# A change to a kernel

A Trainium2 kernel in raw Bass. Each change is traced through the code before it is run; then its result is given, and at the end why.

## The inputs

From the reference program:

~~~python
D_MODEL = 1024
BATCH = 1
SEQ = 512
DEPTH = 2
GRID_W = 64
CTX_LEN = 256
POOL_W = 256
POOL_WINDOWS = (2, 4, 8, 16)
POOL_GROUP = POOL_W // len(POOL_WINDOWS)
CONV_W = 256
CONV_K = 31
DIFF_W = 256
DIFF_HEADS = 4
DIFF_DH = DIFF_W // (2 * DIFF_HEADS)
NA_W = 256
NA_HEADS = 4
NA_DH = NA_W // NA_HEADS
NA_ROWS = 8
NA_COLS = 16
D_MIX = POOL_W + CONV_W + DIFF_W + NA_W
D_FF = 2816
N_MOD = 9
ROPE_BASE = 10000.0
EPS = 1e-6
LN_EPS = 1e-5
Q_BLOCK = 128
NEG_INF = -1e30
OFF_POOL = 0
OFF_CONV = OFF_POOL + POOL_W
OFF_DIFF = OFF_CONV + 2 * CONV_W
OFF_NA = OFF_DIFF + 3 * DIFF_W
D_IN = OFF_NA + 3 * NA_W
kernel_name = "hybrid_parallel_mixer_dit_block"
_drawn_inputs = setup_inputs
def setup_inputs(seed: int = 0) -> dict:
    key = jax.random.key(seed)
    ks = jax.random.split(key, 23)
    nrm = lambda k, shape, s: jax.random.normal(k, shape, jnp.float32) * s
    L, D = DEPTH, D_MODEL
    return {
        'x': nrm(ks[0], (BATCH, SEQ, D), 1.0),
        'c': nrm(ks[1], (BATCH, D), 1.0),
        'ctx': nrm(ks[2], (BATCH, CTX_LEN, D), 1.0),
        'c_ctx': nrm(ks[3], (D,), 1.0),
        'w_mod': nrm(ks[4], (L, D, N_MOD * D), 0.5 * D ** -0.5),
        'b_mod': nrm(ks[5], (L, N_MOD * D), 0.02),
        'g_norm': 1.0 + nrm(ks[6], (L, 3, D), 0.1),
        'ffn_in': nrm(ks[7], (L, 2, D, 2 * D_FF), D ** -0.5),
        'ffn_out': nrm(ks[8], (L, 2, D_FF, D), D_FF ** -0.5),
        'w_in': nrm(ks[9], (L, D, D_IN), D ** -0.5),
        'w_out': nrm(ks[10], (L, D_MIX, D), D_MIX ** -0.5),
        'pool_w': nrm(ks[11], (L, len(POOL_WINDOWS), POOL_GROUP, POOL_GROUP), POOL_GROUP ** -0.5),
        'pool_scale': 1.0 + nrm(ks[12], (L, POOL_W), 0.1),
        'conv_dw': nrm(ks[13], (L, CONV_K, CONV_W), CONV_K ** -0.5),
        'conv_dw_b': nrm(ks[14], (L, CONV_W), 0.02),
        'conv_ln_g': 1.0 + nrm(ks[15], (L, CONV_W), 0.1),
        'conv_ln_b': nrm(ks[16], (L, CONV_W), 0.02),
        'conv_pw': nrm(ks[17], (L, CONV_W, CONV_W), CONV_W ** -0.5),
        'conv_pw_b': nrm(ks[18], (L, CONV_W), 0.02),
        'diff_lambda': nrm(ks[19], (L, 4, DIFF_DH), 0.1),
        'diff_subln_g': 1.0 + nrm(ks[20], (L, 2 * DIFF_DH), 0.1),
        'na_rpb': nrm(ks[21], (L, NA_HEADS, 2 * NA_ROWS - 1, 2 * NA_COLS - 1), 0.1),
        'g_final': 1.0 + nrm(ks[22], (D,), 0.1),
    }
def setup_inputs(seed=0):
    import zlib
    import numpy as np
    out = dict(_drawn_inputs(seed))
    spreads = {}
    factors = {'pool_scale': 2.944,
     'conv_dw_b': 8.0,
     'conv_ln_g': 3.703,
     'conv_ln_b': 23.158,
     'conv_pw_b': 8.0,
     'diff_lambda': 5.851,
     'diff_subln_g': 3.66,
     'na_rpb': 45.157}
    for name, (base, spread) in spreads.items():
        noise = np.random.default_rng([zlib.crc32(name.encode()), seed]).standard_normal(out[name].shape)
        drawn = base * np.exp(spread * noise) if base else spread * noise
        out[name] = jnp.asarray(drawn.astype(out[name].dtype))
    for name, factor in factors.items():
        out[name] = (out[name] * factor).astype(out[name].dtype)
    return out
~~~

## The kernel

This version passes the check below. Parts that the changes do not touch are left out, as marked.

~~~python
import math
import numpy as np
import concourse.bass as bass
from concourse import mybir
F32 = mybir.dt.float32
F32R = mybir.dt.float32r
ALU = mybir.AluOpType
ACT = mybir.ActivationFunctionType
AX_X = mybir.AxisListType.X
P = 128
D = 1024
LAYERS = 2
LAT = 512
CTX = 256
TOK = LAT + CTX
# ... lines 16 to 36 left out
LAG = (4, 5)
# ... lines 38 to 57 left out
class Phase:
    def __init__(self, name, layer, half, group, pairs, kc, tokens, first):
        self.name, self.layer, self.half, self.group = name, layer, half, group
        self.pairs, self.kc, self.tokens, self.first = pairs, kc, tokens, first
        self.next_kc = 0
        self.after_norm = name == "mix_in" or name == "up" and group == 0
def plan_phases():
    out, unit = [], 0
    def add(name, layer, half, group, pairs, kc, tokens):
        nonlocal unit
        p = Phase(name, layer, half, group, pairs, kc, tokens, unit)
# ... lines 69 to 72 left out
    for layer in range(LAYERS):
        last = layer == LAYERS - 1
        for half in range(2):
            tokens = LAT if last and half == 1 else TOK
            for group in range(2):
                add("up", layer, half, group, FG, DC, tokens)
                add("down", layer, half, group, DC // 2, FG, tokens)
# ... lines 80 to 92 left out
def segments(p, mods):
    end = mods + p.after_norm
    out = [(0, 1, mods > 0 and not p.after_norm)]
    if end >= p.pairs - 1:
        out.append((1, p.pairs - 1, True))
    elif end > 1:
        out += [(1, end, True), (end, p.pairs - 1, False)]
    else:
        out.append((1, p.pairs - 1, False))
    return out + [(p.pairs - 1, p.pairs, end >= p.pairs)]
def attention_steps(with_ctx):
    out = []
    for pair in range(HEADS // 2):
        for t, c in [((0, 1), False), ((2, 3), False)] + [((0, 1), True)] * with_ctx:
            out += [("na", 2 * pair + odd, t, c, odd and t[0] == (0 if with_ctx else 2) and c == with_ctx) for odd in range(2)]
    for h in range(HEADS):
        tiles = [(t, False) for t in range(LAT // P)] + [(t, True) for t in range(CTX // P)] * with_ctx
        out += [("diff", h, (t,), c, n == len(tiles) - 1) for n, (t, c) in enumerate(tiles)]
    return out
def turned_at(steps, k):
    if 2 <= k < len(steps) + 2 and steps[k - 2][0] == "na":
        return k - 2
    if 3 <= k < len(steps) + 3 and steps[k - 3][0] == "diff":
# ... lines 116 to 126 left out
def value_jobs(with_ctx):
    jobs, at = [], 0
    for pair in range(HEADS // 2):
        for part in range(na_steps(with_ctx)):
            at += 2
            first = at + 2
            if not jobs:
                jobs.append(("na", pair, part, first + 1, 1))
            else:
                jobs.append(("na", pair, part, first, 1 if part == 2 else 2))
    for h in range(HEADS):
        at += LAT // P + with_ctx * (CTX // P)
        jobs.append(("diff", h, 0, at + 3, 3 + with_ctx if h < HEADS - 1 else 1))
    return jobs
def jobs_by(with_ctx, k):
    return sum(first + n <= k for *_, first, n in value_jobs(with_ctx))
def jobs_before(layer):
    return sum(len(value_jobs(n < LAYERS - 1)) for n in range(layer))
# ... lines 145 to 149 left out
SEMAPHORES = [
# ... lines 151 to 161 left out
    "scores", "neg_max", "exp", "stat", "sums_inverted", "probs", "half_scaled", "first_scaled", "na_hi", "na_lo", "turned", "probs_t", "pv", "head_out",
# ... lines 163 to 166 left out
        self.engine, self.sems, self.n = engine, sems, {}
    def wait(self, name, more=1):
# ... lines 169 to 175 left out
def trunk(nc, xT, cond, w_mod, b_mod, gains, g_final, w_up, w_down, w_in, w_out, pool_w, conv_pw,
          conv_vec, conv_taps, lam_in, subln, rpb, consts, rope, pool_inv, masks, out):
    sems = {name: nc.alloc_semaphore(name) for name in SEMAPHORES}
    cursor = [((nc.sbuf_base + 31) // 32) * 32]
    def place(name, shape, dtype=F32, at=None):
# ... lines 181 to 211 left out
    ones_r = place("ones_r", [P, P], F32R)
    ones = ones_r[:, :].bitcast(F32)
# ... lines 214 to 287 left out
    ps = nc.alloc_psum_tensor("ps", [P, 8 * 512], F32)
    slot = [ps[:, 0:1024], ps[:, 1024:2048]]
    turn = ps[:, 2048:3072]
    outs = ps[:, 3072:4096]
    roots = [turn[:, 0:LAT // 4], turn[:, LAT // 4:LAT // 2]]
    first_roots = [roots[0], outs[:, 1024 - LAT // 8:1024]]
    spread = [turn[:, LAT:2 * LAT], turn[:, LAT // 2:LAT]]
    mod_ps = outs[:, 0:2 * MOD_COLS // QUAD]
    mod_turn = outs[:, 2 * MOD_COLS:4 * MOD_COLS].rearrange("p (t c) -> p t c", t=2)
    first_ps = outs[:, 0:2 * MOD_COLS]
    first_out = [outs[:, 512 + 8 * j:520 + 8 * j].rearrange("p (w c t) -> p w c t", w=2, t=2) for j in range(MOD_FIRST // 2)]
    slot_free = ["slot_free0", "slot_free1"]
    raw_loaded = ["raw_loaded0", "raw_loaded1"]
    def probs_of(steps, k, s):
        j = k - sum(step[0] == "na" for step in steps)
# ... lines 303 to 311 left out
    def of_unit(s, tokens, flat):
        if flat or tokens < TOK:
            return slot[s][:, 0:tokens]
        return slot[s].rearrange("p (b c) -> p b c", b=2)[:, :, 0:EVEN]
# ... lines 316 to 337 left out
    def scores_before(layer):
        return sum(2 * len(attention_steps(n < LAYERS - 1)) for n in range(layer))
    def diff_scores(layer):
        return 2 * sum(s[0] == "diff" for s in attention_steps(layer < LAYERS - 1))
    def na_scores(layer):
        return 2 * HEADS * na_steps(layer < LAYERS - 1)
    def turned_before(layer):
        return sum(sum(len(s[2]) for s in attention_steps(n < LAYERS - 1)) for n in range(layer))
    with nc.Block() as block:
        @block.sync
        def _(sp):
            def load(dst, src, name="inputs"):
                sp.dma_start(dst, src).then_inc(sems[name], 16)
            def source(p, i, s):
                if p.name == "up":
                    return w_up[p.layer, p.half, p.group * FG + i, s]
                if p.name == "down":
                    return w_down[p.layer, p.half, p.group, 2 * i + s]
# ... lines 356 to 415 left out
            for half, (a, b, _) in enumerate(halves(LAT)):
# ... lines 417 to 421 left out
        def _(pool):
# ... lines 423 to 445 left out
            def mixer(layer, mods_before):
# ... lines 447 to 459 left out
                def step(instruction):
# ... lines 461 to 464 left out
                for c, inv in enumerate((act_buf, hid_buf)):
                    pool.wait_ge(sems[slot_free[c]], unit_pairs(layer, "mix_in") + POOL_U // 2 + 1)
                    u = z[:, POOL_U + c, :]
                    step(pool.memset(pool_a[:, :], 0.0))
                    step(pool.memset(pool_b[:, :], 0.0))
                    for a, b, at in parts:
                        step(pool.tensor_copy(pool_a[:, at:at + b - a], u[:, a:b]))
                    n = parts[-1][2] + parts[-1][1] - parts[-1][0] + PPAD
                    step(pool.tensor_tensor(pool_b[:, 1:n], pool_a[:, 0:n - 1], pool_a[:, 1:n], ALU.add))
                    if c == 0:
                        step(pool.tensor_tensor(pool_a[DH:P, 1:n - 1], pool_b[DH:P, 0:n - 2], pool_b[DH:P, 2:n], ALU.add))
                        halves = (pool_b, pool_a)
                    else:
                        step(pool.tensor_tensor(pool_a[:, 1:n - 1], pool_b[:, 0:n - 2], pool_b[:, 2:n], ALU.add))
                        step(pool.tensor_tensor(pool_b[:, 2:n - 2], pool_a[:, 0:n - 4], pool_a[:, 4:n], ALU.add))
                        step(pool.tensor_tensor(pool_a[DH:P, 4:n - 4], pool_b[DH:P, 0:n - 8], pool_b[DH:P, 8:n], ALU.add))
                        halves = (pool_b, pool_a)
                    for g, buf in enumerate(halves):
                        rows = slice(DH * g, DH * g + DH)
                        for a, b, at in parts:
                            step(pool.tensor_tensor(inv[rows, a:b], buf[rows, at:at + b - a], inv[rows, a:b], ALU.mult))
# ... lines 486 to 494 left out
                def mask_band(h, row):
                    if row == 1:
                        t.wait("band_step")
                    m = mask[:, row:row + 1, :].to_broadcast([P, RPB_R - 1, GRID_W])
# ... lines 499 to 514 left out
                for k, (kind, h, tiles, ctx, last) in enumerate(steps):
# ... lines 516 to 532 left out
                    factor = nrsum[:, e - 1:e] if kind == "diff" else rsum[:, e:e + 1]
                    factor = factor.to_broadcast([P, keys.stop - keys.start])
                    probs = probs_of(steps, k, 1)
                    pool.tensor_tensor(probs[:, keys], probs[:, keys], factor, ALU.mult).then_inc(sems["half_scaled"], 1)
                    if kind == "diff":
# ... lines 538 to 544 left out
            for n_phase, (p, (b0, n)) in enumerate(zip(PHASES, MOD_PLAN)):
# ... lines 546 to 553 left out
                if p.name == "mix_out" or p.name == "down" and p.group == 1:
# ... lines 555 to 558 left out
        def _(act):
# ... lines 560 to 564 left out
                act.wait_ge(sems["unit_done"], 2 * i + (p.first + s + 1))
# ... lines 566 to 571 left out
            def root(tokens, half, sums=roots):
                a, b, _ = halves(tokens)[half]
# ... lines 574 to 604 left out
            def first_y():
                (a0, b0, _), (a1, b1, _) = halves(TOK)
# ... lines 607 to 638 left out
            def up(p, mods):
# ... lines 640 to 646 left out
                    act.wait_ge(sems["unit_done"], 2 * i + (p.first + 1))
# ... lines 648 to 651 left out
                    act.wait_ge(sems["slot_free1"], i + (pair0 + 1))
                    act.activation(h_hi[:, i, 0:n], hid_buf[:, 0:n], ACT.Copy).then_inc(sems["hidden_hi"], 1)
                act.wait_ge(sems["y_lo"], y_made[0])
                for a, b, _ in segments(p, mods):
# ... lines 656 to 661 left out
            def down(p, mods, squares):
# ... lines 663 to 672 left out
                for a, b, _ in segments(p, mods):
# ... lines 674 to 680 left out
            def down_last(p, norm):
                i, s0 = p.pairs - 1, ssq_made[0]
                (a0, b0, _), (a1, b1, _) = halves(p.tokens)
# ... lines 684 to 709 left out
            def mix_in(p):
# ... lines 711 to 717 left out
                def conv_root():
                    t.wait("conv_var")
                    act.activation(conv_quad[:, 0:n // 4], outs[:, 0:n // 4], ACT.Sqrt, bias=eps_t[:, 1:2], scale=1.0 / W).then_inc(sems["conv_sqrt"], 1)
# ... lines 721 to 731 left out
                        act.wait_ge(sems["unit_done"], 2 * i + (p.first + s + 1))
# ... lines 733 to 748 left out
            def mixer(layer):
# ... lines 750 to 759 left out
                def pool_scale():
                    for c in range(WC):
                        t.wait("pool_mm")
                        act.activation(z[:, POOL_U + c, 0:n], (turn, outs)[c][:, 0:n], ACT.Identity,
                                       scale=cvecs[:, layer, 4, c:c + 1]).then_inc(sems["pool_out"], 1)
                def conv_bias(c):
                    t.wait("conv_pw")
                    act.activation(z[:, CONV_A + 2 * c, 0:n], outs[:, 0:n], ACT.Identity,
# ... lines 768 to 773 left out
                jobs = value_jobs(with_ctx)
                norm_at = None
                copied_at, done = {}, {}
                for n_job, (kind, h, part, first, n_iter) in enumerate(jobs):
                    c = 6 + h if kind == "na" else 4 + h // 2
                    copied_at = {at: chunk for at, chunk in copied_at.items() if chunk != c}
                    copied_at[first + n_iter - 1] = c
                    done[c] = n_job + 1
                def copy_out(c):
                    act.wait_ge(sems["pv"], jobs_before(layer) + done[c])
                    act.activation(mixed[c][:, 0:n], outs[:, 0:n], ACT.Copy).then_inc(sems["head_out"], 1)
                def exponentials(k, s):
                    kind, h, tiles, ctx, _ = steps[k]
                    keys = slice(LAT, TOK) if ctx else slice(0, TOK)
                    t.wait("neg_max")
                    free = k - 4 if k >= 4 and steps[k - 4][0] == "diff" else k - 2
                    if free >= 0 and (kind == "na" or steps[free][0] == "na" or free == k - 4):
# ... lines 791 to 793 left out
                    act.activation(probs_of(steps, k, s)[:, keys], slot[s][:, keys], ACT.Exp, bias=nmax[:, e:e + 1],
                                   accum_out=esum[:, e:e + 1]).then_inc(sems["exp"], 1)
                def copy_probs(k, q):
                    kind, h, tiles, ctx, last = steps[turned_at(steps, k)]
# ... lines 798 to 807 left out
                for k in range(len(steps) + 4):
# ... lines 809 to 849 left out
                    if copy_chunk is not None and copy_chunk != MIX_ORDER[-1]:
                        copy_out(copy_chunk)
                        if copy_chunk < 6:
                            t.wait("head_out")
                            act.activation(act_buf[:, 0:n], mixed[copy_chunk][:, 0:n], ACT.Square).then_inc(sems["head_sq"], 1)
                            norm_at = k + 1
                        else:
                            t.skip("head_out")
# ... lines 858 to 861 left out
                for n_made, m in enumerate(MIX_ORDER):
                    if n_made == DC // 2:
                        copy_out(MIX_ORDER[-1])
                        t.wait("head_out")
# ... lines 866 to 873 left out
            for p, (b0, mods) in zip(PHASES, MOD_PLAN):
                if p.name == "up":
                    up(p, mods)
                elif p.name == "down":
                    down(p, mods, squares=p.group == 1)
                    if p.group == 1:
# ... lines 880 to 887 left out
        def _(dve):
# ... lines 889 to 917 left out
            def mod_finish(b):
                dve.wait_ge(sems["mod_sum"], b - (MOD_FIRST - 1))
                dve.tensor_tensor(mod_diag[:, :, :], mod_ps.rearrange("p (n a) -> p n a", a=P // QUAD),
                                  quad_of[:, :].rearrange("p (n a) -> p n a", n=1).to_broadcast([P, 4, P // QUAD]),
# ... lines 922 to 925 left out
                dve.tensor_tensor(mod_vec[:, :, bass.ds(2 * b, 2)], mod_out[:, :].rearrange("p (t c) -> p t c", t=2),
                                  mod_bias[:, :, bass.ds(2 * b, 2)].to_broadcast([P, 2, 2]),
# ... lines 928 to 934 left out
            def invert_root(tokens, half):
                a, b, _ = halves(tokens)[half]
# ... lines 937 to 987 left out
                    dve.wait_ge(sems["unit_done"], 2 * i + (p.first + 2))
# ... lines 989 to 995 left out
                                      ALU.mult).then_inc(sems["slot_free1"], 1)
# ... lines 997 to 1008 left out
            def down(p, b0, mods, squares, gate):
# ... lines 1010 to 1013 left out
                if p.group == 0:
# ... lines 1015 to 1017 left out
                def body(i, ahead, with_mod, first):
                    if with_mod:
                        mod_block(b0 + i)
                    for s in range(2):
                        dve.wait_ge(sems["unit_done"], 2 * i + (p.first + s + 1))
                        for k, lo, hi, at in ((0, 0, EVEN, 0), (0, EVEN, LAT, LAT), (1, LAT, TOK, 2 * LAT - EVEN)) if n == TOK else ((0, 0, LAT, 0),):
                            ins = dve.scalar_tensor_tensor(x[:, 2 * i + s, lo:hi], slot[s][:, at:at + hi - lo],
# ... lines 1025 to 1043 left out
            def final_half(half):
                a, b, _ = halves(LAT)[half]
# ... lines 1046 to 1049 left out
            def down_last(p, b0, mods, norm):
# ... lines 1051 to 1056 left out
                def update(s, half):
# ... lines 1058 to 1060 left out
                    return dve.scalar_tensor_tensor(x[:, m, lo:hi], slot[s][:, at:at + hi - lo], gates[:, k, m:m + 1], x[:, m, lo:hi],
                                                    ALU.mult, ALU.add)
                def add_square(half):
                    lo, hi, _ = parts[half]
# ... lines 1065 to 1068 left out
                    dve.wait_ge(sems["unit_done"], 2 * i + p.first + s + 1)
# ... lines 1070 to 1104 left out
            def mix_in(p):
# ... lines 1106 to 1111 left out
                def convolve(n):
                    for _ in range(n):
# ... lines 1114 to 1135 left out
                def conv_center():
                    t.wait("conv_mean")
                    for c in range(WC):
                        for (a, b), at in zip(spans(n), (CONV_LAT, CONV_CTX)):
                            ins = dve.scalar_tensor_tensor(sq[c][:, a:b], outs[:, a:b], -1.0 / W, conv_acc[c][:, at], ALU.mult, ALU.add)
# ... lines 1141 to 1144 left out
                def conv_normalize():
                    t.wait("conv_spread")
                    for c in range(WC):
                        dve.tensor_tensor(sq[c][:, 0:n], sq[c][:, 0:n], outs[:, 0:n], ALU.mult).then_inc(sems["conv_norm"], 1)
# ... lines 1149 to 1152 left out
                for u in range(Z_UNITS):
# ... lines 1154 to 1159 left out
                    if u == CONV_G + 1:
                        copied(CONV_G)
                        copied(CONV_G + 1)
                        for c in range(WC):
                            for kind, (a, b) in kinds(TOK if with_ctx else LAT):
                                at = a + HALO * (kind + 1)
# ... lines 1166 to 1197 left out
            def mixer(layer):
# ... lines 1199 to 1213 left out
                def maxima(k, s):
                    kind, h, tiles, ctx, _ = steps[k]
# ... lines 1216 to 1218 left out
                    dve.tensor_reduce(nmax[:, e:e + 1], slot[s][:, keys], AX_X, ALU.max,
                                      negate=True).then_inc(sems["neg_max"], 1)
                def invert_sums(k):
# ... lines 1222 to 1225 left out
                    if steps[k][0] == "diff":
# ... lines 1227 to 1234 left out
                def scale_probs(k):
                    kind, h, tiles, ctx, _ = steps[k]
# ... lines 1237 to 1240 left out
                    ins.then_inc(sems["first_scaled" if kind == "diff" else "probs"], 1)
# ... lines 1242 to 1247 left out
                def copy_second(k):
                    m = turned_at(steps, k)
                    if m is None or steps[m][0] != "na":
                        return
                    kind, h, tiles, ctx, last = steps[m]
# ... lines 1253 to 1262 left out
                for k in range(len(steps) + 4):
# ... lines 1264 to 1284 left out
                    if 2 <= k < len(steps) + 2:
                        kind, h, tiles, ctx, last = steps[k - 2]
                        if last and kind == "diff" and h == 1:
# ... lines 1288 to 1307 left out
                dve.wait_ge(sems["mod_vec"], 2 * j + 2)
                for tok in range(2):
                    ins = dve.scalar_tensor_tensor(scale1[:, tok, part], mod_vec[:, tok, DC + 2 * j:DC + 2 * j + 2], 1.0,
                                                   gain[:, 0, part], ALU.add, ALU.mult)
                ins.then_inc(sems["first_scale"], 1)
            def first_y():
                (a0, b0, _), (a1, b1, _) = halves(TOK)
                def low_parts(m):
                    t.wait("y_hi")
                    dve.scalar_tensor_tensor(y_lo[:, m, a0:b0], normed[m % 4][:, a0:b0], mod_vec[:, 0, m:m + 1],
                                             y_hi[:, m, a0:b0].bitcast(F32), ALU.add, ALU.subtract).then_inc(sems["y_lo"], 1)
                    t.wait("first_hi")
                    dve.scalar_tensor_tensor(y_lo[:, m, a1:b1], normed[m % 4][:, a1:b1], mod_vec[:, 1, m:m + 1],
                                             y_hi[:, m, a1:b1].bitcast(F32), ALU.add, ALU.subtract).then_inc(sems["y_lo"], 1)
                t.wait("spread0")
                t.wait("spread1")
                for m in range(DC):
                    if m % 2 == 0:
                        if m:
                            low_parts(m - 1)
                        first_mods(m // 2)
                        dve.wait_ge(sems["first_scale"], m // 2 + 1)
                    if m >= 4:
                        dve.wait_ge(sems["y_lo"], 2 * m - 6)
                    dve.scalar_tensor_tensor(normed[m % 4][:, a0:b0], x[:, m, a0:b0], scale1[:, 0, m:m + 1], spread[0][:, 0:b0 - a0],
                                             ALU.mult, ALU.mult).then_inc(sems["normed0"], 1)
                    dve.scalar_tensor_tensor(normed[m % 4][:, a1:b1], x[:, m, a1:b1], scale1[:, 1, m:m + 1], spread[1][:, 0:b1 - a1],
                                             ALU.mult, ALU.mult).then_inc(sems["normed1"], 1)
                    if m == 0:
                        first_split(0)
                        first_split(1)
                    if m % 2:
                        low_parts(m - 1)
                low_parts(DC - 1)
                y_made[0] += 2 * DC
            t.wait("first_in", 32)
            squares_made[0] += DC
            invert_root(TOK, 0)
            invert_root(TOK, 1)
            first_y()
            dve.wait_ge(sems["inputs"], 16 * 9)
            blocks = ident[:, :].rearrange("p (a q) -> p a q", q=QUAD)
            dve.tensor_reduce(quad_of[:, :], blocks, AX_X, ALU.add).then_inc(sems["quadsum"], 1)
            dve.tensor_reduce(mod_turn[:, 0, 0:QUAD], ident[:, :].rearrange("p (a q) -> p q a", q=QUAD), AX_X,
                              ALU.add).then_inc(sems["quadsum"], 1)
            dve.wait_ge(sems["quadsum"], 2)
            dve.tensor_copy(quadsum[:, :, :], mod_turn[:, 0:1, 0:QUAD].to_broadcast([P, P // QUAD, QUAD])).then_inc(sems["quadsum"], 1)
            for p, (b0, mods) in zip(PHASES, MOD_PLAN):
                if p.name == "up":
                    up(p, b0 - p.after_norm, mods)
                elif p.name == "down":
                    down(p, b0, mods, squares=p.group == 1, gate=2 if p.half == 0 else 8)
                    if p.group == 1:
                        down_last(p, b0, mods, next_norm(p))
                elif p.name == "mix_in":
                    mix_in(p)
                    mixer(p.layer)
                else:
                    down(p, 0, 0, squares=True, gate=5)
                    down_last(p, 0, 0, next_norm(p))
            invert_root(LAT, 1)
            final_half(1)
        @block.tensor
        def _(pe):
            t = Tally(pe, sems)
            y_made, hidden, ssq_made, squares_made = [0], [0], [0], [0]
            def product(s, k, kc, rhs_hi, rhs_lo, ranges, opens=None, closes=None):
                opens = k == 0 if opens is None else opens
                closes = k == kc - 1 if closes is None else closes
                for n, (w, r) in enumerate(((w_hi, rhs_hi), (w_lo, rhs_hi), (w_hi, rhs_lo))):
                    for a, b, at in ranges:
# ... lines 1379 to 1384 stand in the diff
            def norm_reduce(tokens, half):
                a, b, _ = halves(tokens)[half]
                q = (b - a) // 4
                for src, last in ((ssq, False), (sq[1], True)):
                    pe.wait_ge(sems["square" if last else "sum_squares"], (squares_made if last else ssq_made)[0])
                    for g in range(4):
                        mm = pe.matmul(roots[half][32 * g:32 * g + 32, 0:q], ones[:, 0:32], src[:, a + q * g:a + q * g + q],
                                       start=not last, stop=last)
                mm.then_inc(sems["norm_sum"], 1)
            def norm_spread(tokens, half):
                a, b, _ = halves(tokens)[half]
                q = (b - a) // 4
                t.wait("rstd")
                for g in range(4):
                    row, rows = (pick[:, g - 1, :], P) if g else (ones[0:1, :], 1)
                    mm = pe.matmul(spread[half][:, q * g:q * g + q], row, rquads[half][0:rows, 0:q], start=True, stop=True)
                mm.then_inc(sems[f"spread{half}"], 1)
            def first_mods(j):
                for b in (j, MOD_FIRST // 2 + j):
                    pe.wait_ge(sems[f"mod_first{b}"], 16)
                if j:
                    pe.wait_ge(sems["first_rows"], j)
                else:
                    pe.wait_ge(sems["first_pad"], 15)
                for k in range(DC):
                    g = k % 4
                    mm = pe.matmul(first_ps[QUAD * g:QUAD * g + QUAD, :], cact_pad[:, k, :], mod_start[:, j::MOD_FIRST // 2, k, :],
                                   start=(k < 4), stop=(k >= 4))
                mm.then_inc(sems["first_sum"], 1)
            def first_turn(j):
                pe.wait_ge(sems["first_rows"], j + 1)
                for w in range(2):
                    for c in range(MOD_COLS // P):
                        at = MOD_COLS * w + P * c
                        mm = pe.matmul(first_out[j][:, w, c, :], first_rows[j % 2][:, at:at + P], kind_of[:, :], start=True, stop=True)
                mm.then_inc(sems["first_turn"], 1)
            def run_last(p, b0, with_mod, rhs_hi, rhs_lo):
                i = p.pairs - 1
                (a0, c0, _), (a1, c1, _) = halves(p.tokens)
                for s in range(2):
                    pe.wait_ge(sems["split_lo"], 2 * i + p.first + s + 1)
                    pe.wait_ge(sems[slot_free[s]], p.first // 2 + i)
                    for k in range(p.kc):
                        mm = product(s, k, p.kc, rhs_hi, rhs_lo, [(a0, c0, 0)])
                    mm.then_inc(sems["early_done"], 1)
                if with_mod:
                    mod_reduce(b0 + i)
                for s in range(2):
                    for k in range(p.kc):
                        if s == 0 and k == p.kc // 3:
                            ssq_made[0] += DC - 1
                            squares_made[0] += DC
                            norm_reduce(p.tokens, 0)
                        if s == 0 and k == p.kc // 3 + 5:
                            norm_spread(p.tokens, 0)
                        mm = product(s, k, p.kc, rhs_hi, rhs_lo, [(a1, c1, LAT)])
                    mm.then_inc(sems["unit_done"], 1)
                ssq_made[0] += 1
                squares_made[0] += 2
            def conv_mean(layer):
                pe.wait_ge(sems["conv_acc"], (layer + 1) * WC * CONV_K)
                for (a, b), at in zip(spans(TOK if layer < LAYERS - 1 else LAT), (CONV_LAT, CONV_CTX)):
                    for c in range(WC):
                        mm = pe.matmul(outs[:, a:b], ones[:, :], conv_acc[c][:, at], start=(c == 0), stop=(c == WC - 1))
                mm.then_inc(sems["conv_mean"], 1)
            def conv_variance(layer):
                t.wait("conv_sq", WC)
                q = (TOK if layer < LAYERS - 1 else LAT) // 4
                for c in range(WC):
                    for g in range(4):
                        mm = pe.matmul(outs[32 * g:32 * g + 32, 0:q], ones[:, 0:32], conv_square[c][:, q * g:q * g + q],
                                       start=(c == 0), stop=(c == WC - 1))
                mm.then_inc(sems["conv_var"], 1)
            def conv_spread(layer):
                t.wait("conv_rstd")
                q = (TOK if layer < LAYERS - 1 else LAT) // 4
                for g in range(4):
                    row, rows = (pick[:, g - 1, :], P) if g else (ones[0:1, :], 1)
                    for a, b in spans(TOK):
                        lo, hi = max(a, q * g), min(b, q * g + q)
                        if lo < hi:
                            mm = pe.matmul(outs[:, lo:hi], row, conv_quad[0:rows, lo - q * g:hi - q * g], start=True, stop=True)
                mm.then_inc(sems["conv_spread"], 1)
            def run(p, b0, mods, rhs_hi, rhs_lo, ready, made):
                pair0 = p.first // 2
                def body(i, first, with_mod, tokens):
                    def unit_ready(s):
                        pe.wait_ge(sems["split_lo"], 2 * i + (p.first + s + 1))
                        if pair0 or not first:
                            pe.wait_ge(sems[slot_free[s]], i + pair0)
                    if first and p is PHASES[0]:
                        for k in range(p.kc):
                            pe.wait_ge(sems[ready], made + 2 * k + 2)
                            for s in range(2):
                                if k == 0:
                                    unit_ready(s)
                                mm = product(s, k, p.kc, rhs_hi, rhs_lo, even_spans(tokens))
                                if k == p.kc - 1:
                                    mm.then_inc(sems["unit_done"], 1)
                            if k in (1, 3):
                                first_mods(2 + k // 2)
                            if k in (2, 4):
                                first_turn(1 + k // 2)
                        t.wait("inputs", 16 * 9)
                    elif first and p.after_norm:
                        parts = [h for h in halves(p.tokens) if h[1] <= tokens]
                        for half, (a, b, _) in enumerate(parts):
                            for step in range(LAG[half] + p.kc):
                                if half == 0 and step == 3 and pair0:
                                    norm_reduce(p.tokens, 1)
                                if half == 0 and step == 5 and pair0:
                                    norm_spread(p.tokens, 1)
                                for s, k in ((0, step), (1, step - LAG[half])):
                                    if 0 <= k < p.kc:
                                        if k == 0 and half == 0:
                                            unit_ready(s)
# ... lines 1501 to 1506 stand in the diff
                    elif first and p.name == "mix_out":
                        t.wait("head_sq")
                        for s, lo, hi in ((0, 0, 2), (None, 0, 0), (0, 2, 4), (1, 0, 4), (0, 4, 7), (1, 4, 7), (0, 7, 8), (1, 7, 8)):
                            if s is None:
                                for a, b in spans(tokens):
                                    mm = pe.matmul(turn[:, a:b], pairsum[:, :], act_buf[:, a:b], start=True, stop=True)
                                mm.then_inc(sems["head_sum"], 1)
                                t.skip("head_sqrt")
                                continue
                            if lo == 0:
                                unit_ready(s)
                            for n in range(lo, hi):
                                if s == 0:
                                    pe.wait_ge(sems[ready], made + n + 1)
                                mm = product(s, MIX_ORDER[n], p.kc, rhs_hi, rhs_lo, even_spans(tokens), n == 0, n == DC - 1)
                            if hi == DC:
                                mm.then_inc(sems["unit_done"], 1)
                    else:
                        for s in range(2):
                            unit_ready(s)
                            for k in range(p.kc):
                                if first and s == 0:
                                    pe.wait_ge(sems[ready], made + k + 1)
                                mm = product(s, k, p.kc, rhs_hi, rhs_lo, even_spans(tokens))
                                if k == p.kc - 1:
                                    mm.then_inc(sems["unit_done"], 1)
                                if p.name == "mix_in" and isinstance(i, int):
                                    if (i, s, k) == (p.pairs - 2, 1, p.kc - 1):
                                        conv_mean(p.layer)
                                    if (i, s, k) == (p.pairs - 1, 0, p.kc - 1):
                                        conv_variance(p.layer)
                                    if (i, s, k) == (p.pairs - 1, 1, 3):
                                        conv_spread(p.layer)
                    if with_mod:
                        mod_reduce(b0 + i)
                if p.name == "mix_in":
                    parts = [(a, b, False, tokens) for a, b, tokens in z_segments(p.layer)]
                else:
                    parts = [(a, b, with_mod, p.tokens) for a, b, with_mod in segments(p, mods)]
                for a, b, with_mod, tokens in parts:
                    if b == p.pairs and (p.name == "mix_out" or p.name == "down" and p.group == 1):
                        run_last(p, b0, with_mod, rhs_hi, rhs_lo)
                    elif b - a == 1:
                        body(a, a == 0, with_mod, tokens)
                    else:
                        with loop(pe, a, b) as i:
                            body(i, False, with_mod, tokens)
            def mixer(layer):
                with_ctx = layer < LAYERS - 1
                n = TOK if with_ctx else LAT
                pairs_done = unit_pairs(layer, "mix_in") + Z_UNITS // 2
                def turn_values():
                    for k in range(TOK // P):
                        if k >= 2:
                            t.wait(("v_ready0", "v_ready1")[k % 2])
                        for c in range(2 * WC):
                            src = z[:, (DIFF_V, DIFF_V + 1, NA_V, NA_V + 1)[c], P * k:P * k + P]
                            mm = pe.transpose(turn[:, 512 * (k % 2) + P * c:512 * (k % 2) + P * c + P], src, ident[:, :])
                        mm.then_inc(sems["v_turned"], 1)
                def pool_products():
                    t.wait("v_ready0")
                    t.wait("v_ready1")
                    t.wait("mixer_weights", 16 * 5)
                    for c in range(WC):
                        t.wait("pool_d")
                        if c:
                            t.wait("conv_norm", WC)
                        for a, b in spans(n):
                            mm = pe.matmul((turn, outs)[c][:, a:b], pool_sb[:, c, :], z[:, POOL_U + c, a:b], start=True, stop=True)
                        mm.then_inc(sems["pool_mm"], 1)
                def conv_pointwise(m):
                    if m == 0:
                        t.wait("conv_act", WC)
                        t.wait("pool_out")
                    else:
                        t.wait("conv_out")
                    for a, b in spans(n):
                        for c in range(WC):
                            mm = pe.matmul(outs[:, a:b], pw_sb[:, c, P * m:P * m + P], sq[c][:, a:b],
                                           start=(c == 0), stop=(c == WC - 1))
# ... lines 1587 to 1592 stand in the diff
                        pe.wait_ge(sems[slot_free[s]], pairs_done)
                    if kind == "diff":
                        tile = tiles[0]
                        if tile == 0 and not ctx and s == 0:
                            pe.wait_ge(sems[f"stacked{h % 2}"], 16 * 12 * (2 * layer + h // 2 + 1))
                    else:
                        rows = slice(DH * (h % 2), DH * (h % 2) + DH)
                        q, key, tile = NA_Q + h // 2, NA_K + h // 2, tiles[s]
                    at = (LAT if ctx else 0) + P * tile
                    band = kind == "na" and not ctx
                    split = kind == "na" and h >= 2
                    if split:
                        pe.wait_ge(sems["na_lo"], 2 * (layer + 1))
                        for n_part, (left, right) in enumerate(((na_hi[0], na_hi[1]), (na_hi[0], na_lo[1]), (na_lo[0], na_hi[1]))):
                            for a, b in spans(TOK)[1 if ctx else 0:]:
                                mm = pe.matmul(slot[s][:, a:b], left[rows, at:at + P], right[rows, a:b],
                                               start=(n_part == 0), stop=(n_part == 2 and not (band and a == 0)))
                    for a, b in () if split else spans(TOK)[1 if ctx else 0:]:
                        if kind == "diff":
                            mm = pe.matmul(slot[s][:, a:b], stacks[h][s][0:3 * DIFF_DH, at:at + P],
                                           stacks[h][2 + s][0:3 * DIFF_DH, a:b], start=True, stop=True)
                        else:
                            mm = pe.matmul(slot[s][:, a:b], z[rows, q, at:at + P], z[rows, key, a:b],
                                           start=True, stop=not (band and a == 0))
                    if band:
                        if tile == 0:
                            pe.wait_ge(sems["band_ready"], HEADS * layer + h + 1)
                        j = GRID_H - 2 - 2 * tile
                        pe.wait_ge(sems["backward_r"], 1)
                        pe.matmul(slot[s][:, 0:LAT], backward_r[:, :], band_high[h % 2][:, j:j + GRID_H, :], start=False, stop=False)
                        mm = pe.matmul(slot[s][:, 0:LAT], backward_r[:, :], band_low[h][:, j:j + GRID_H, :], start=False, stop=True)
                    mm.then_inc(sems["scores"], 1)
                steps = attention_steps(with_ctx)
                conv_at = CONV_STEP
# ... lines 1627 to 1632 stand in the diff
                    share = -(-len(products) // n_iter)
                    products = products[share * i:share * (i + 1)]
                    if piece is None:
                        return products
                    middle = len(products) // 2
                    return products[middle:] if piece else products[:middle]
                def pair_values(pair, part, i, n_iter, piece):
                    a, b, of_ctx = PAIR_PARTS[part]
                    keys = range(LAT // P if of_ctx else 0, TOK // P)
                    for key in piece_of(keys, i, n_iter, piece):
                        for s in range(2):
                            col = W + DH * (2 * pair + s)
                            moving = ctx_probs[s][:, key - LAT // P, :] if of_ctx else probs_t[s][:, key, a:b]
                            mm = pe.matmul(outs[DH * s:DH * s + DH, a:b], v_sb[:, key, col:col + DH], moving,
                                           start=(key == keys[0]), stop=(key == keys[-1]))
                    if i == n_iter - 1 and piece != 0:
                        mm.then_inc(sems["pv"], 1)
                def head_values(h, part, i, n_iter, piece):
                    rows = slice(DH * (h % 2), DH * (h % 2) + DH)
                    products = [(key, False) for key in range(TOK // P)]
                    products += [(key, True) for key in range(LAT // P, TOK // P)] * with_ctx
                    for key, of_ctx in piece_of(products, i, n_iter, piece):
                        if of_ctx:
                            n_key = key - LAT // P
                            mm = pe.matmul(outs[rows, LAT:TOK], v_sb[:, key, DH * h:DH * h + DH], ctx_probs[h % 2][:, n_key, :],
                                           start=(n_key == 0), stop=(key == TOK // P - 1))
                        else:
                            mm = pe.matmul(outs[rows, 0:LAT], v_sb[:, key, DH * h:DH * h + DH], probs_t[h % 2][:, key, :],
                                           start=(key == 0), stop=(key == TOK // P - 1))
                    if i == n_iter - 1 and piece != 0:
                        mm.then_inc(sems["pv"], 1)
                tiles_turned = turned_before(layer)
                def transpose_probs(k, s):
                    kind, h, tiles, ctx, _ = steps[k]
                    if s == 0:
                        t.wait("probs")
                    else:
                        pe.wait_ge(sems["half_scaled"], scores_before(layer) // 2 + k + 1)
                    if tiles_turned:
                        pe.wait_ge(sems["probs_t"], tiles_turned)
                    probs = probs_of(steps, k, s)
                    for n_key, key in enumerate(range(LAT // P if ctx else 0, TOK // P)):
                        mm = pe.transpose(turn[:, P * n_key:P * n_key + P], probs[:, P * key:P * key + P], ident[:, :])
                    mm.then_inc(sems["turned"], 1)
                for k in range(len(steps) + 4):
                    turned = None if turned_at(steps, k) is None else steps[turned_at(steps, k)]
                    for s in range(2):
                        if k < len(steps):
                            scores(k, s)
                        if turned and s < len(turned[2]):
                            if k == 2 and s == 0:
                                t.wait("pool_out")
                            if k == sqrt_at and s == 0:
                                t.wait("head_sqrt")
                            transpose_probs(turned_at(steps, k), s)
                            tiles_turned += 1
                        if s == 0:
                            for kind, h, part, first, n_iter in jobs:
                                if first < k < first + n_iter:
                                    (pair_values if kind == "na" else head_values)(h, part, k - first, n_iter, 0)
                    if k == 0:
                        turn_values()
                    if k == 1:
                        pool_products()
                    if k in (conv_at, conv_at + 1):
                        conv_pointwise(k - conv_at)
                    if k == norm_at:
                        t.wait("head_sq")
                        pe.wait_ge(sems["probs_t"], tiles_turned)
                        for a, b in spans(n):
# ... lines 1703 to 1705 left out
                    for kind, h, part, first, n_iter in jobs:
                        if first <= k < first + n_iter:
                            if k == first:
                                pe.wait_ge(sems["probs_t"], turned_before(layer) + tiles_of(first - (2 if kind == "na" else 3)))
                                if part == 0 and (kind == "na" or h % 2 == 0):
                                    t.wait("head_out" if kind == "diff" or h else "conv_out")
                            (pair_values if kind == "na" else head_values)(h, part, k - first, n_iter, None if k == first else 1)
                            if kind == "diff" and h == 1 and k == first + n_iter - 1:
                                norm_at = k + 1
                t.skip("head_out")
# ... lines 1716 to 1720 left out
            for m in range(DC):
                pe.wait_ge(sems["square"], m + 1)
                for half, (a, b, _) in enumerate(halves(TOK)):
# ... lines 1724 to 1739 left out
            for p, (b0, mods) in zip(PHASES, MOD_PLAN):
                if p.name in ("up", "mix_in", "mix_out"):
                    if p.name != "up" or p.group == 0:
# ... lines 1743 to 1751 left out
                else:
                    run(p, b0, mods, h_hi, h_lo, "hidden_lo", hidden[0] - FG)
                    if p.group == 1:
# ... lines 1755 to 1819 left out
def kernel(**inputs):
# ... lines 1821 to 1824 left out
    args = {k: nc.dram_tensor(f"in_{k}", a.shape, F32, kind="ExternalInput").ap() for k, a in arrays.items()}
    args["out"] = nc.dram_tensor("out_x", (P, DC, LAT), F32, kind="ExternalOutput").ap()
# ... lines 1827 to 1830 left out
~~~

## The check

Each version is built for the chip and then run in the instruction-level simulator with its race detector on. The run must end, and the outputs must be finite and agree with the reference within bounds. A version can fail by a data race, a semaphore race, a deadlock, NaN or inf, wrong values, a read of memory that it has not written, or a refusal by the build. The simulator fills memory that was never written with NaN and refuses most reads of bytes that still belong to an earlier tile.

## Change 1, to the kernel above

~~~diff
--- before.py
+++ after.py
@@ -1379,6 +1379,10 @@
                         mm = pe.matmul(slot[s][:, at:at + b - a], w[s][:, k, :], r[:, k, a:b],
                                        start=(opens and n == 0), stop=(closes and n == 2))
                 return mm
+            def keep_clock(s, n):
+                for _ in range(n):
+                    pe.matmul(slot[s][:, TOK:1024].rearrange("p (a q) -> p a q", a=2), ones_r[:, :],
+                              ones_r[:, :].rearrange("p (a q) -> p a q", a=1).to_broadcast([P, 2, P]), start=True, stop=True)
             def mod_reduce(b):
                 pe.wait_ge(sems["mod_quads"], b - (MOD_FIRST - 1))
                 pe.matmul(mod_ps, quadsum[:, :, :], mod_quads[:, :], start=True, stop=True).then_inc(sems["mod_sum"], 1)
@@ -1501,6 +1505,8 @@
                                         if s == 0:
                                             pe.wait_ge(sems[ready], made + half * DC + k + 1)
                                         mm = product(s, k, p.kc, rhs_hi, rhs_lo, [(a, b, a)])
+                                        if half == 0 and step < LAG[half]:
+                                            keep_clock(1, 2)
                                         if k == p.kc - 1 and half == len(parts) - 1:
                                             mm.then_inc(sems["unit_done"], 1)
                         pe.wait_ge(sems[ready], made + 2 * DC)
@@ -1587,6 +1593,8 @@
                     mm.then_inc(sems["conv_pw"], 1)
                 def scores(k, s):
                     kind, h, tiles, ctx, _ = steps[k]
+                    if k in sparse:
+                        keep_clock(s, 3)
                     if k:
                         t.wait("exp")
                     else:
@@ -1627,6 +1635,8 @@
                 pe.wait_ge(sems["rope_done"], layer + 1)
                 norm_at = sqrt_at = None
                 jobs = value_jobs(with_ctx)
+                working = {k for *_, first, n_iter in jobs for k in range(first, first + n_iter)}
+                sparse = {k for k in range(2, len(steps)) if k not in working}
                 def tiles_of(n):
                     return sum(len(step[2]) for step in steps[:n])
                 def piece_of(products, i, n_iter, piece):
~~~

### Trace

1. Hunks in order.
- Hunk 1 adds `keep_clock(s, n)`: n PE matmuls into `slot[s][:, TOK:1024]`, both operands from `ones_r`, `start=True, stop=True`, no wait and no increment.
- Hunk 2 calls `keep_clock(1, 2)` in the `first and p.after_norm` branch when `half == 0 and step < LAG[half]`.
- Hunk 3 calls `keep_clock(s, 3)` at the top of `scores`, above `t.wait("exp")`.
- Hunk 4 defines `working` and `sparse`, build-time sets only.

2. Footprint. `slot[0] = ps[:, 0:1024]` is banks 0 and 1; `slot[1]` is banks 2 and 3. Columns 768:1024 are the upper half of bank 1 (s=0) or bank 3 (s=1), on 128 partitions. The lower half, columns 512:768, holds the context keys `LAT:TOK`. The output [128, 2, 128] is 256 fp32 columns inside one bank, matching the moving operand [128, 2, 128].

3. Operands. `ones_r` is F32R in SBUF; its fp32 view `ones` is read by `norm_reduce`, and its writer is in lines left out. The moving operand has a zero step on a free dim; the Trainium skill does not say whether an F32R matmul accepts that, so a build refusal stays possible but unshown.

4. Hunk 2, slot ownership. LAG[0] = 4. At step 0 the inner loop runs (0, 0): `unit_ready(0)`, the wait on `ready`, `product`, then `keep_clock(1, 2)` into bank 3. The pair (1, -4) is skipped. Steps 0 to 3 each write bank 3. `unit_ready(1)`, which holds `pe.wait_ge(sems[slot_free[s]], i + pair0)` for slot 1, comes only at step 4 (k = 0). Can a reader of slot 1 from the previous phase still be active? The previous phase ends in `run_last`, whose second half lands at `[(a1, c1, LAT)]`, bank 3 for s=1, and DVE reads it in `down_last`'s `update`. The wait `pe.wait_ge(sems[ready], made + half * DC + k + 1)` precedes the dummy, but it concerns half 0; `norm_reduce(p.tokens, 1)` comes only at step 3. Whether DVE's half-1 update of slot 1 is ordered before the first `y_lo` increment is decided in lines left out. Open.

5. Hunk 2, written-bits. Slot 1's group opens at step 4, after the last dummy at step 3, with `start=(opens and n == 0)`; slot 0's open group sits in banks 0 and 1. No open group loses its bits here.

6. Hunk 4, by hand for layer 0 (`with_ctx` true). `attention_steps` gives 3 parts × 2 heads × 2 pairs = 12 na steps and 4 × 6 = 24 diff steps, 36 in all. `na_steps` is left out; 3 fits `na_scores` = 2·4·3 = 24 = 2 × 12. The na jobs (first, n_iter): (5,1), (6,2), (8,1), (10,2), (12,2), (14,1). Diff: `at` = 18, 24, 30, 36 gives (21,4), (27,4), (33,4), (39,1). So `sparse` = {2, 3, 4, 9, 15 to 20, 25, 26, 31, 32}. Steps 2 and 3 are included whatever `na_steps` is, since the first job starts at 5.

7. Hunk 3, k = 2, s = 0. The last writer of slot 0 is `scores(1, 0)`: step 1 is ("na", 1, (0,1), ctx False), writing spans of `TOK`, banks 0 and 1. Its readers are DVE `maxima`, `tensor_reduce(..., slot[s][:, keys], ...)`, and ACT `exponentials`, `activation(..., slot[s][:, keys], ACT.Exp)`, where `keys = slice(0, TOK)`; that covers columns 512:768 of bank 1. ACT waits `neg_max` and increments `exp`.

8. The guard is `t.wait("exp")`, one count per call for k ≥ 1 (the body of `Tally.wait` is left out; `more=1`). Call (1,0) takes count 1 = exp(0,0), (1,1) takes 2 = exp(0,1), (2,0) takes 3 = exp(1,0). The dummies of (2,0) are issued before that third wait. Does any other PE wait cover exp(1,0)? Between `scores(1, 1)` and `scores(2, 0)` stands `pool_products` (`v_ready`, `pool_d`, `conv_norm`), whose producers are partly unseen, so this trip is not proved alone.

9. A middle trip, k = 16, s = 1 (diff). Since `scores(16, 0)`, which waited for exp(15,0), PE runs `transpose_probs(13, 0)`: `t.wait("probs")` and `probs_t` concern step 13 and older. No job has first < 16 < first + n_iter. Then `keep_clock(1, 3)` writes bank 3 while exp(15,1), step 15 being head 0 latent tile 3 with keys 0:768, reads bank 3; its count is awaited only on the next line. ACT issues exp(15,1) after exp(15,0), so knowing the earlier says nothing of the later. The Trainium skill's "PSUM — Partial Sum Buffer" states that two engines in one bank × quadrant collide even at disjoint columns. Nothing orders this pair.

10. Last sparse trip, k = 32: step 31 is head 3 tile 1, keys 0:768 again. Semaphore counts are untouched, and the dummy values (128.0 if `ones_r` holds ones) lie outside `keys`.

11. Weighing. The missing order in hunk 3 exists on every schedule: a PE write to bank 1 or 3 above the wait that frees it. Hunk 2 may be an earlier instance of the same kind. A build refusal of the broadcast operand is only possible. The bytes are disjoint, so a pass would need a detector blind to banks. The expected first failure is a PSUM bank conflict reported as a data race.

Verdict before the run: it fails with a data race (chance of passing: 14 in 100).

### Result

The version failed with a data race.

~~~text
PsumBankConflict: PSUM bank conflict (core 0): PE WRITE(ps) and the earlier DVE READ(ps) both use PSUM bank 3, partitions 0-31, and nothing orders them: the earlier instruction is DVE instruction #827 and engine PE is only synchronized with DVE instructions through #826.
Prior Instruction I-4853 : DVE TensorScalarPtr wait:S[unit_done]>=60 out=[dt.float32@x_49_set+5888:[[6144, 128], [1, 256]]] in=[dt.float32@ps_set+1536:[[4096, 128], [1, 256]], dt.float32@gates_72_set+15:[[16, 128], [1, 1]], dt.float32@x_49_set+5888:[[6144, 128], [1, 256]]] op0=AluOpType.mult reverse0=False op1=AluOpType.add reverse1=False apply_transpose=False is_tensor_scalar_addr=False is_scalar_tensor_tensor=True is_tensor_tensor_scan=False negate_second_output=False  update:S[slot_free1]++1
Current Instruction I-10089 :  PE Matmult out=[dt.float32@ps_set+1792:[[4096, 128], [1, 256]]] in=[dt.float32r@ones_r_74_set:[[128, 128], [0, 2], [1, 128]], dt.float32r@ones_r_74_set:[[128, 128], [1, 128]]] start_tensor_calc=True stop_tensor_calc=True tile_size=(128, 128) tile_position=(0, 0) 
~~~

## Trying a fix

PE's `keep_clock` write at ps columns 1792:2048, the upper half of bank 3, is not ordered after DVE instruction #827, the read of columns 1536:1792. PE is synchronized with DVE only through #826. The DVE read is x chunk 7, columns 512:768, waits `unit_done` >= 60 and increments `slot_free1`: it is `update` for slot 1 in `down_last`. Hunk 2's `keep_clock(1, 2)` runs at steps 0 to 3, while `unit_ready(1)` takes `slot_free1` only at step 4. The repair must take that wait after the first `product` and before the first dummy, which delays neither real product of slot 0 at k = 0 nor any count. Hunk 3 has the same slip: `keep_clock(s, 3)` stands above `t.wait("exp")`, which frees the slot. It belongs below that wait.

~~~diff
--- before.py
+++ after.py
@@ -1507,4 +1507,6 @@
                                         mm = product(s, k, p.kc, rhs_hi, rhs_lo, [(a, b, a)])
                                         if half == 0 and step < LAG[half]:
+                                            if step == 0:
+                                                pe.wait_ge(sems["slot_free1"], i + pair0)
                                             keep_clock(1, 2)
                                         if k == p.kc - 1 and half == len(parts) - 1:
@@ -1594,10 +1596,10 @@
                 def scores(k, s):
                     kind, h, tiles, ctx, _ = steps[k]
-                    if k in sparse:
-                        keep_clock(s, 3)
                     if k:
                         t.wait("exp")
                     else:
                         pe.wait_ge(sems[slot_free[s]], pairs_done)
+                    if k in sparse:
+                        keep_clock(s, 3)
                     if kind == "diff":
                         tile = tiles[0]
~~~

The first dummy now follows the `slot_free1` increment of the last update. That update feeds the squares which `norm_reduce` awaits at step 3, and steps 0 to 2 signal nothing, so the earlier wait should not deadlock. The attention dummies follow the exponential that last read their slot, and the real group opens after them. No count changes. A hidden user of the slots' upper columns in left-out lines is the remaining risk, and it looks small. Chance of passing: 88 in 100.

The patched version passed the check.

The passing run confirms that the one added `slot_free1` wait, taken at step 0, is enough order and does not deadlock; it was in the simulator, not on a chip. The patch cures the fault. Slot 0's products for k = 1 to 4, which stood before `unit_ready(1)`, now come after the wait for slot 1. That the update feeds `norm_reduce`'s squares is a guess at left-out lines; if it holds, the products for k = 3 and 4 waited for that update already. Hunk 3's dummies no longer run while PE waits for the exponential. Hunk 3's move was not tested alone, so its need is not proven.

## Why change 1 failed

The deciding rule comes from the message and agrees with the Trainium skill, "PSUM — Partial Sum Buffer": two engines may not use one bank and quadrant unordered, even at disjoint columns. On a chip an overlap raises a collision error and can give DVE wrong data for `x`. Before the change, the first write to slot 1 in this branch came after `unit_ready(1)`.

The trace in hindsight. The verdict named the data race but rested on a different site: step 11 ranked hunk 3 first, while the message reports hunk 2. Step 4 described the real pair and left it "Open" on left-out lines; the message settles it as unordered. It also settles step 3: the build accepted the broadcast operand. Step 5 put slot 0's open group in banks 0 and 1; while the dummies of hunk 2 run, only half 0 is being multiplied, and its group lies in bank 0 alone. Its conclusion stands. Steps 6 and 8 leaned on the unprinted `na_steps` and `Tally.wait`.

To carry over. When a filler matmul is added into unused columns of a PSUM slot, check that a wait issued before the filler orders it after the last access of any other engine to the same bank and quadrant; the wait that frees the slot does this. In a lagged loop, the wait for the second slot may come several steps later.
